# A change to a kernel

A Trainium2 kernel in Tile. Each change is traced through the code before it is run; then its result is given, and at the end why.

## The inputs

From the reference program:

~~~python
D_MODEL = 1024
BATCH = 1
SEQ = 256
DEPTH = 2
GRID_W = 64
CTX_LEN = 256
N_MIXERS = 2
N_A_LAYERS = (DEPTH + 1) // 2
N_B_LAYERS = DEPTH // 2
D_FF = 2816
N_MOD = 9
EPS = 1e-6
ROPE_BASE = 10000.0
Q_BLOCK = 128
NEG_INF = -1e30
A_HEADS = 8
A_HEAD_DIM = 64
A_V_DIM = 2 * A_HEAD_DIM
A_QKV_COLS = 3 * A_HEADS * A_V_DIM
A_WIDTH = A_HEADS * A_V_DIM
B_Q_HEADS = 16
B_KV_HEADS = 4
B_HEAD_DIM = 64
B_GROUP = B_Q_HEADS // B_KV_HEADS
B_QKV_COLS = (B_Q_HEADS + 2 * B_KV_HEADS) * B_HEAD_DIM
B_WIDTH = B_Q_HEADS * B_HEAD_DIM
WINDOW = 128
BAND_BLOCK = 128
N_BRANCH = 4
A_HEADS_2 = 4
A_HEAD_DIM_2 = 128
A_WIDTH_2 = A_HEADS_2 * A_HEAD_DIM_2
IDX_HEADS = 4
IDX_DIM = 64
TOPK_MAX = 256
CB_WIDTH = 512
CB_CONV = 31
CC_WIDTH = 512
CC_CONV = 3
SB_HEADS = 4
SB_HEAD_DIM = 128
SB_WIDTH = SB_HEADS * SB_HEAD_DIM
FFN_CONV = 3
ROPE_THETA = 500000.0
ROT_FRACTION_DIV = 4
BLOCK_Q = 128
NORM_EPS = 1e-6
N_IN = sum(SPLIT_SIZES)
_drawn_inputs = setup_inputs
def setup_inputs(seed=0):
    out = dict(first_inputs(seed))
    for name, value in second_inputs(seed + 1).items():
        if name != "x":
            out[name + "_2"] = value
    return out
def setup_inputs(seed=0):
    import zlib
    import numpy as np
    out = dict(_drawn_inputs(seed))
    spreads = {}
    factors = {'b_q_gain': 6.836,
     'b_k_gain': 6.495,
     'b_sink': 8.0,
     'g_qa_2': 7.305,
     'g_ka_2': 6.951,
     'g_kidx_2': 3.006,
     'cb_conv_b_2': 2.858,
     'cb_ln_b_2': 5.791}
    for name, (base, spread) in spreads.items():
        noise = np.random.default_rng([zlib.crc32(name.encode()), seed]).standard_normal(out[name].shape)
        drawn = base * np.exp(spread * noise) if base else spread * noise
        out[name] = __import__('jax').numpy.asarray(drawn.astype(out[name].dtype))
    for name, factor in factors.items():
        out[name] = (out[name] * factor).astype(out[name].dtype)
    return out
~~~

## The kernel

This version passes the check below. Parts that the changes do not touch are left out, as marked.

~~~python
import math
from contextlib import ExitStack, contextmanager
import numpy as np
import concourse.bass as bass
import concourse.tile as tile
from concourse import mybir
from concourse._compat import with_exitstack
F32 = mybir.dt.float32
F32R = mybir.dt.float32r
I32 = mybir.dt.int32
AF = mybir.ActivationFunctionType
OP = mybir.AluOpType
AX = mybir.AxisListType
D = 1024
NC = 8
L = 256
DFF = 2816
NH = DFF // 128
EPS = 1e-6
NEG = -1e30
LAM_INIT = 0.8 - 0.6 * math.exp(-0.3 * 0)
W_IN_AQ, W_IN_AK, W_IN_AV = 0, 512, 1024
W_IN_IDX = 1536
W_IN_GA, W_IN_GB = 1860, 2372
W_IN_CB, W_IN_CC, W_IN_CX = 2884, 3396, 3908
W_IN_SQ, W_IN_SK, W_IN_SV = 4420, 4932, 5444
W_IN_GATE = 5956
ALL = [getattr(mybir.EngineType, e) for e in ("DVE", "Activation", "PE", "SP")]
# ... lines 29 to 33 left out
C_ID, C_COS, C_SIN, C_BAND, C_TRI, C_NEG, C_INV = 0, 128, 256, 384, 640, 768, 896
C_COLS = 896 + 24
def shape_constants():
# ... lines 37 to 57 left out
    return t
class Act:
    def __init__(s, room, n, T):
        s.per = 1024 // T
        m = (n + s.per - 1) // s.per
        s.hi = [room((128, s.per, T), F32R) for _ in range(m)]
        s.lo = [room((128, s.per, T), F32R) for _ in range(m)]
    def pair(s, k, sl=slice(None)):
        i, j = divmod(k, s.per)
        return s.hi[i][:, j, sl], s.lo[i][:, j, sl]
class Net:
    def __init__(s, ctx, tc, A, out):
        s.tc, s.nc, s.A, s.out = tc, tc.nc, A, out
        s.n = 0
        pool = lambda name, bufs, **k: ctx.enter_context(tc.tile_pool(name=name, bufs=bufs, **k))
        s.cp = pool("const", 1)
        s.rp = pool("raw", 3)
        s.wp = pool("wparts", 4)
        s.hp = pool("h", 8)
        s.tp = pool("tmp", 4)
        s.sp = pool("small", 8)
        s.mp = pool("misc", 2)
        s.pp = pool("psum", 4, space=bass.MemoryType.PSUM)
        s.late = ExitStack()
        s.cls = "m"
        s.turns = True
        s.bg, s.seen, s.turn, s.every = [], [None, None], 0, 1
    @contextmanager
    def side(s, cls):
        was, s.cls = s.cls, cls
        yield
        s.cls = was
    @contextmanager
    def phase(s, big, tp=1, ts=1, tu=1, **more):
        with s.tc.tile_pool(name=s.nm("phase"), bufs=1) as s.ph:
            s.bufs = dict(big=big, tp=tp, ts=ts, tu=tu, **more)
            yield
            assert not s.bg or all(c == "m" for _, c in s.bg)
    def nm(s, p):
        s.n += 1
        return f"{p}{s.n}"
    def const(s, shape, dt=F32, name="c"):
        n = s.nm(name)
        return s.cp.tile(shape, dt, name=n, tag=n)
    def room(s, tag):
        return lambda shape, dt=F32: s.ph.tile(list(shape), dt, name=s.nm(tag), tag=tag, bufs=s.bufs[tag])
    def big(s, shape, dt=F32):
        return s.room("big")(shape, dt)
    def tmp(s, shape=(128, 512), dt=F32):
        if s.cls == "m":
            return s.tp.tile(list(shape), dt, name=s.nm("tmp"), tag="tm")
        return s.room("t" + s.cls)(shape, dt)
    def small(s, shape, dt=F32):
        return s.sp.tile(list(shape), dt, name=s.nm("sm"), tag="s" + s.cls, bufs=8)
    def ps(s, shape=(128, 512), cls=None):
        cls = cls or s.cls
        return s.pp.tile(list(shape), F32, name=s.nm("ps"), tag="p" + cls, bufs=dict(m=3, p=1, s=2, u=2)[cls])
    def hact(s, n, T):
        return Act(lambda shape, dt: s.hp.tile(list(shape), dt, name=s.nm("h"), tag="h"), n, T)
    def act(s, n, T):
        return Act(s.big, n, T)
    def beside(s, gen, cls="s"):
        s.bg.append((gen, cls))
        return gen
    @contextmanager
    def behind(s, *engines):
        left, found = set(engines), []
        for ins in reversed(s.nc.cur_bb.bb.instructions):
            if not left:
                break
            if ins.engine in left:
                left.remove(ins.engine)
                found.append(ins)
        with ExitStack() as stack:
            for ins in found:
                stack.enter_context(s.tc.issue_after(ins))
            yield
    def pinned(s, gen, *engines):
        while True:
            with s.behind(*engines):
                if next(gen, s) is s:
                    return
            yield
    def step(s, i=0):
        gen, cls = s.bg.pop(i)
        with s.side(cls):
            if next(gen, s) is not s:
                s.bg.insert(len(s.bg) if s.turns else i, (gen, cls))
    def pause(s):
        for _ in range(4):
            yield
    def pump(s):
        s.turn += 1
        for mine in (False, True):
            at = [i for i, (_, cls) in enumerate(s.bg) if (cls == "p") == mine]
            if at and not (mine and s.turn % s.every):
                s.step(at[0])
    def finish(s, gen, until=lambda: False):
        while not until():
            at = [i for i, (g, _) in enumerate(s.bg) if g is gen]
            if not at:
                return
            s.step(at[0])
    def raw(s, src):
        shape = list(src.shape)
        t = s.rp.tile(shape, F32, name=s.nm("raw"), tag="raw")
        s.nc.sync.dma_start(t, src)
        return t
    def wparts(s, view):
        shape = list(view.shape)
        hi = s.wp.tile(shape, F32R, name=s.nm("whi"), tag="whi")
        lo = s.wp.tile(shape, F32R, name=s.nm("wlo"), tag="wlo")
        s.nc.scalar.activation(hi, view, AF.Copy)
        s.nc.vector.tensor_tensor(lo, view, hi.bitcast(F32), OP.subtract)
        return hi, lo
    def mm3(s, o, a, b, first, last):
        mm = s.nc.tensor.matmul
        mm(o, a[0], b[0], start=first, stop=False)
        mm(o, a[0], b[1], start=False, stop=False)
        mm(o, a[1], b[0], start=False, stop=last)
    def split_sb(s, dst, src):
        hi, lo = dst
        s.nc.scalar.activation(hi, src, AF.Copy)
        s.nc.vector.tensor_tensor(lo, src, hi.bitcast(F32), OP.subtract)
    def weights(s, w, row0, K, col0, ncols):
        step, pstep = 2048 // K, 1024 // K
        for c0 in range(0, ncols, step):
            n = min(step, ncols - c0)
            raw = s.raw(w[row0:row0 + 128 * K, col0 + c0:col0 + c0 + n].rearrange("(k p) n -> p k n", p=128))
            for p0 in range(0, n, pstep):
                yield (c0 + p0,) + s.wparts(raw[:, :, p0:min(p0 + pstep, n)])
    def lin_t(s, w, row0, K, col0, ncols, x, T, cb):
        for c0, hi, lo in s.weights(w, row0, K, col0, ncols):
            for j in range(hi.shape[2] // 128):
                o = s.ps((128, T))
                js = slice(j * 128, (j + 1) * 128)
                for k in range(K):
                    s.mm3(o, (hi[:, k, js], lo[:, k, js]), x.pair(k), k == 0, k == K - 1)
                cb(c0 // 128 + j, o)
                s.pump()
# ... lines 198 to 200 left out
        def run(i, st):
            if i == len(parts):
                parts.append(next(come))
            if i not in o:
                o[i] = s.ps((128, 2 * L))
            sl = slice(st * L, (st + 1) * L)
            _, hi, lo = parts[i]
            for k in range(NC):
                s.mm3(o[i][:, sl], (hi[:, k, :], lo[:, k, :]), x.pair(k, sl), k == 0, k == NC - 1)
            if not st:
                (on_u if i > 1 else on_g)(i % 2, o[i])
            s.pump()
# ... lines 213 to 219 left out
        pair = [lambda sl, a=a, k=k: a.pair(k, sl) for a, n in x for k in range(n)]
        gen = iter(())
# ... lines 222 to 237 left out
    def drain(s, gen):
        for _ in gen:
            pass
    def lin_n(s, x, groups, *jobs, between=()):
        parts, outs = [], []
        for w, col0, ncols, _ in jobs:
            kk = 2048 // ncols if ncols in (256, 512) else 4
            kp = kk // 2
            views = []
            for k0 in range(0, NC, kk):
                raw = s.raw(w[128 * k0:128 * (k0 + kk), col0:col0 + ncols].rearrange("(k p) n -> p k n", p=128))
                for kq in range(0, kk, kp):
                    views.append((k0 + kq, raw[:, kq:kq + kp, :]))
            parts.append(views)
            outs.append({})
        def run(i, g, ti, k0, hi, lo):
            if g not in outs[i]:
                outs[i][g] = s.ps((128, len(groups[g]), jobs[i][2]))
            mm, o, t = s.nc.tensor.matmul, outs[i][g][:, ti, :], groups[g][ti]
            for j in range(hi.shape[1]):
                k = k0 + j
                a = x.pair(k, slice(t * 128, (t + 1) * 128))
                mm(o, a[0], hi[:, j, :], start=k == 0, stop=False)
                mm(o, a[0], lo[:, j, :], start=False, stop=False)
                mm(o, a[1], hi[:, j, :], start=False, stop=k == NC - 1)
        def done(i):
            with s.side("p"):
                jobs[i][3]([outs[i][g] for g in range(len(groups))])
            for g in groups:
                for _ in g:
                    s.pump()
        if all(len(g) == 1 for g in groups):
            for i in range(len(jobs)):
                for k0, v in parts[i]:
                    hi, lo = s.wparts(v)
                    for g in range(len(groups)):
                        run(i, g, 0, k0, hi, lo)
                done(i)
            return
        ready = [[(k0,) + s.wparts(v) for k0, v in p] for p in parts]
        for g in range(len(groups)):
            if g == 1:
                s.drain(between)
            for i in range(len(jobs)):
                for ti in range(len(groups[g])):
                    for part in ready[i]:
                        run(i, g, ti, *part)
                if g == len(groups) - 1:
                    done(i)
    def rsqrt(s, m, n):
        v = s.nc.vector
        y, a = s.small((128, n)), s.small((128, n))
        yi = y.bitcast(I32)
        v.tensor_scalar(yi, m.bitcast(I32), 1, None, op0=OP.logical_shift_right)
        v.tensor_scalar(yi, yi, -1.0, float(0x5F3759DF), op0=OP.mult, op1=OP.add)
        for _ in range(3):
            v.tensor_tensor(a, y, y, OP.mult)
            v.scalar_tensor_tensor(a, a, -0.5, m, op0=OP.mult, op1=OP.mult)
            v.scalar_tensor_tensor(y, a, 1.5, y, op0=OP.add, op1=OP.mult)
        return y
    def mean_eps(s, src, n, scale=1.0):
        m = s.small((128, n))
        s.nc.vector.tensor_scalar(m, src, scale, EPS, op0=OP.mult, op1=OP.add)
        return m
    def col_sums(s, src, w, more=None):
        o = s.ps((128, 2, 2), "s")
        for t in range(2):
            sl = slice(t * 128, (t + 1) * 128)
            s.nc.tensor.matmul(o[:, t, :], src[:, sl], w, start=True, stop=more is None)
            if more is not None:
                s.nc.tensor.matmul(o[:, t, :], more[:, sl], w, start=False, stop=True)
        return o[:, :, 0]
    def row_bcast(s, y):
        o = s.ps((128, L), "s")
        for t in range(2):
            s.nc.tensor.transpose(o[:, t * 128:(t + 1) * 128], y[:, t:t + 1].to_broadcast([128, 128]), s.ident)
        return o
    def square_sums(s, src, n, w):
        acc = s.mp.tile([128, L], F32, name=s.nm("acc"), tag="acc")
        for c in range(n - 1):
            q = acc if c == 0 else s.tmp((128, L))
            s.nc.scalar.activation(q, src(c), AF.Square)
            if c:
                s.nc.vector.tensor_tensor(acc, acc, q, OP.add)
        q = s.tmp((128, L))
        s.nc.scalar.activation(q, src(n - 1), AF.Square)
        return s.col_sums(acc, w, q)
    def watch(s, st):
        s.seen[st] = []
    def see(s, st, c):
        if s.seen[st] is None:
            return
        first = not s.seen[st]
        q = s.mp.tile([128, L], F32, name=s.nm("acc"), tag="acc") if first else s.tmp((128, L))
        s.nc.scalar.activation(q, s.X[st][:, c, :], AF.Square)
        if len(s.seen[st]) == 2:
            acc, last = s.seen[st]
            s.nc.vector.tensor_tensor(acc, acc, last, OP.add)
            s.seen[st].pop()
        s.seen[st].append(q)
    def x_rstd(s, st):
        if s.seen[st] is None:
            s.watch(st)
            for c in range(NC):
                s.see(st, c)
        sums = s.col_sums(s.seen[st][0], s.mean_d, s.seen[st][1])
        s.seen[st] = None
        return s.rsqrt(s.mean_eps(sums, 2), 2)
# ... lines 346 to 360 left out
    def norm_begun(s, *a):
        gen = s.norm_mod(*a)
        next(gen)
        return gen
    def norm_gain(s, g):
        v = s.nc.vector
        raw, h = s.hact(NC, L), s.hact(NC, L)
# ... lines 368 to 373 left out
        r = s.mp.tile([128, 2], F32, name=s.nm("rstd"), tag="rstd")
        v.tensor_copy(r, y)
        rp = s.row_bcast(y)
        rb = s.mp.tile([128, L], F32, name=s.nm("rb"), tag="rb")
        s.nc.scalar.activation(rb, rp, AF.Copy)
        def scaled():
            for c in range(NC):
                t = s.tmp((128, L))
                v.scalar_tensor_tensor(t, s.X[0][:, c, :], g[:, c:c + 1], rb, op0=OP.mult, op1=OP.mult)
                s.split_sb(h.pair(c), t)
                yield
        return raw, r, rb, h, s.beside(scaled(), "m")
    def add_gated(s, l, j):
        def add(m, o, st):
            s.mod_ready(l, j)
            x = s.X[st][:, m, :]
            s.nc.vector.scalar_tensor_tensor(x, o, s.mods[l][:, j * 8 + m, st:st + 1], x, op0=OP.mult, op1=OP.add)
            s.see(st, m)
        return add
    def by_stream(s, T, add):
        def cb(m, o):
            for st in range(T // L):
                add(m, o[:, st * L:(st + 1) * L], st)
        return cb
    def add_plain(s, m, o, scale=1.0):
        x = s.X[0][:, m, :]
        s.nc.vector.scalar_tensor_tensor(x, o, scale, x, op0=OP.mult, op1=OP.add)
        s.see(0, m)
    def ffn(s, first, h, more, T, wg, gcol, wu, ucol, wo, pre, mul, cb, tail=None):
        groups = [[0, 1]] + [list(range(a, a + 4)) for a in range(2, NH, 4)]
        last = None
# ... lines 405 to 410 left out
                def on_g(j, o):
                    got[j] = pre(g[c0 + j], o, head)
                def on_u(j, o):
                    t = s.tmp((128, T))
                    mul(t, got[j], o, head)
                    s.split_sb(a.pair(c0 + j), t)
# ... lines 417 to 431 left out
    def silu_t(s, c, o, head):
        t = s.tmp((128, o.shape[1]))
        s.nc.scalar.activation(t, o, AF.Silu)
        return t
    def mul_t(s, dst, g, u, head):
        s.nc.vector.tensor_tensor(dst, g, u, OP.mult)
    def ffn_mod(s, h, ready, T, l, j, wi, wo, after=None):
        add = s.add_gated(l, j + 2)
        nxt = tail = None
        if after:
            nxt = s.hact(NC, T)
            tail = add, lambda: s.norm_mod(nxt, 1, *after)
        with s.phase(big=8):
            s.ffn(h, h, ready, T, wi, 0, wi, DFF, wo, s.silu_t, s.mul_t, s.by_stream(T, add), tail)
        return nxt, after and s.norm_begun(nxt, 0, *after)
    def load_rows(s, items):
        total = sum(a.shape[0] for _, a in items)
        store = s.const((128, total), name="cols")
        at = 0
# ... lines 451 to 466 left out
        at = 0
        for cur, n in batches:
            st = s.mp.tile([128, 128], F32, name=s.nm("rows"), tag="rows")
# ... lines 470 to 477 left out
    def bcast_rows(s, name, ap, n, t=None):
        if t is None:
            t = s.const((128, n), name=name)
        s.nc.sync.dma_start(t, bass.AP(tensor=ap.tensor, offset=ap.offset, ap=[[0, 128], [1, n]]))
        return t
    def setup(s):
        nc, A, v = s.nc, s.A, s.nc.vector
        s.col, s.half, s.gain, s.rope = {}, {}, {}, {}
        s.K = s.const((128, C_COLS), name="K")
        nc.sync.dma_start(s.K[:, C_ID:C_COS], A["consts"][:, C_ID:C_COS])
        s.ident = s.K[:, C_ID:C_ID + 128]
        xp = s.late.enter_context(s.tc.tile_pool(name="xctx", bufs=1))
        s.X = [s.const((128, NC, L), name="X"), xp.tile([128, NC, L], F32, name="Xc")]
# ... lines 491 to 499 left out
        for _ in rows:
# ... lines 501 to 508 left out
    def load_x(s):
        nc, A = s.nc, s.A
        for _ in range(2):
            next(s.ada_gen[0])
        tiles = []
        for st, name in ((1, "ctx"), (0, "x")):
            for t in range(2):
                raw = s.wp.tile([128, D], F32, name=s.nm("x"), tag="whi")
# ... lines 517 to 519 left out
        for _ in s.late_rows[0]:
            pass
        for st, raw in ((1, tiles[:2]), (0, tiles[2:])):
# ... lines 523 to 528 left out
    def store_x(s):
        nc = s.nc
        ot = [s.rp.tile([128, D], F32, name=s.nm("raw"), tag="raw") for _ in range(2)]
        for c in range(0, NC, 4):
            for t in range(2):
                o = s.ps((128, 4, 128))
                for cc in range(4):
                    nc.tensor.transpose(o[:, cc, :], s.X[0][:, c + cc, t * 128:(t + 1) * 128], s.ident)
                nc.vector.tensor_copy(ot[t][:, c * 128:(c + 4) * 128], o.rearrange("p c q -> p (c q)"))
                nc.sync.dma_start(s.out[0, t * 128:(t + 1) * 128, c * 128:(c + 4) * 128],
                                  ot[t][:, c * 128:(c + 4) * 128])
    def ada(s, l):
        nc, w = s.nc, s.A["ada_w"][l]
        mod, bias = s.mods[l], s.col[f"ada_b{l}"]
        for G in range(5):
            n = 2048 if G < 4 else 1024
            q = n // 4
            kk = 2048 // n
            o = s.ps((128, q))
            for k0 in range(0, NC, kk):
                raw = s.raw(w[128 * k0:128 * (k0 + kk), 2048 * G:2048 * G + n].rearrange("(k p) n -> p k n", p=128))
                for kj in range(kk):
                    k = k0 + kj
                    for j in range(4):
                        nc.tensor.matmul(o[32 * j:32 * j + 32, :], s.csil[:, k, :], raw[:, kj, j * q:(j + 1) * q],
                                         start=k == 0, stop=k == NC - 1)
                for _ in range(2 if G > 1 or l else 1):
                    yield
            t = s.tmp((128, q))
            nc.vector.tensor_copy(t, o)
            if G or l:
                yield
            nb = q // 128
            o2 = s.ps((128, nb, 128))
            for b in range(nb):
                nc.tensor.transpose(o2[:, b, :], t[:, b * 128:(b + 1) * 128], s.ident)
            nj = n // 128
            dst = mod[:, 16 * G:16 * G + nj, :].rearrange("p (j b) t -> p b j t", b=nb)
            b_ap = bias[:, 16 * G:16 * G + nj].rearrange("p (j b) -> p b j", b=nb)
            for st in range(2):
                nc.vector.tensor_tensor(dst[:, :, :, st], o2.rearrange("p b (j q) -> p b j q", q=32)[:, :, :, st],
                                        b_ap, OP.add)
            for jm in range(2 * G, min(2 * G + 2, 9)):
                mv = mod[:, 8 * jm:8 * jm + 8, :]
                if jm % 3 == 1:
# ... lines 574 to 578 left out
    def mod_ready(s, l, j):
        while s.ada_at[l] <= j // 2:
            with s.side("m"):
                next(s.ada_gen[l])
    def head_tables(s):
# ... lines 584 to 586 left out
        for m in "ab":
            for x in "qk":
                key = m + x
                g = s.bcast_rows("g" + key, A[f"{m}_{x}_gain"], 64)
                if x == "q":
                    v.tensor_scalar(g, g, 64 ** -0.5, None, op0=OP.mult)
                c = s.const((128, 2, 64), name="rc")
                sn = s.const((128, 2, 64), name="rs")
                v.tensor_tensor(c, cos, g[:, None, :].to_broadcast([128, 2, 64]), OP.mult)
                g3 = g.rearrange("p (a b n) -> p a b n", a=2, b=2)
                for t in range(2):
# ... lines 598 to 600 left out
                                           op0=OP.mult, op1=OP.mult)
                    v.tensor_tensor(d4[:, :, 1, :], s4[:, :, 1, :], g3[:, :, 0, :], OP.mult)
                s.rope[key] = (c, sn)
                s.gain[key] = g
                yield
        s.sink = s.bcast_rows("sink", A["b_sink"], 16)
        lv = s.bcast_rows("lam", A["a_lambda"], 256, s.mp.tile([128, 256], F32, name="lam", tag="rb"))
        pr = s.mp.tile([128, 2, 64], F32, name="lamp", tag="rows")
        l4 = lv.rearrange("p (a b n) -> p a b n", a=2, b=2)
        v.tensor_tensor(pr, l4[:, :, 0, :], l4[:, :, 1, :], OP.mult)
        e = s.const((128, 2), name="lame")
        v.tensor_reduce(e, pr, axis=AX.X, op=OP.add)
        nc.scalar.activation(e, e, AF.Exp)
        s.neg_lam = s.const((128, 1), name="nlam")
        v.scalar_tensor_tensor(s.neg_lam, e[:, 1:2], -LAM_INIT, e[:, 0:1], op0=OP.add, op1=OP.subtract)
        s.subln = s.const((128, 1), name="subln")
        v.tensor_scalar(s.subln, s.col["subln"], 1.0 - LAM_INIT, None, op0=OP.mult)
    def head_norm(s, banks, nh, dh, r=None):
        v = s.nc.vector
        n = len(banks) * nh
        ss = s.small((128, n))
        for i, b in enumerate(banks):
            q = s.tmp((128, nh, dh))
            s.nc.scalar.activation(q, b, AF.Square)
            v.tensor_reduce(ss[:, i * nh:(i + 1) * nh], q, axis=AX.X, op=OP.add)
        if r is None:
            y = s.rsqrt(s.mean_eps(ss, n, 1.0 / dh), n)
        else:
            r2, m = s.small((128, len(banks))), s.small((128, n))
            v.scalar_tensor_tensor(r2, r, 1.0 / dh, r, op0=OP.mult, op1=OP.mult)
            for i in range(len(banks)):
                sl = slice(i * nh, (i + 1) * nh)
                v.tensor_scalar(m[:, sl], ss[:, sl], r2[:, i:i + 1], EPS, op0=OP.mult, op1=OP.add)
            y = s.rsqrt(m, n)
# ... lines 635 to 638 left out
    def unload(s, bank):
        x = s.tmp((128, 2, 4, 64))
        s.nc.scalar.activation(x, bank.rearrange("p t (h d) -> p t h d", d=64), AF.Copy)
        return x
    def scale_heads(s, x, r):
        x = x.rearrange("p t h d -> p (t h) d")
        s.nc.vector.tensor_tensor(x, x, r[:, :, None].to_broadcast([128, 8, 64]), OP.mult)
    def rope_lat(s, x, key, out):
        v = s.nc.vector
        c, sn = s.rope[key]
        u = s.tmp((128, 2, 4, 64))
        for t in range(2):
# ... lines 651 to 657 left out
            v.tensor_tensor(out(t), u[:, t], x[:, t], OP.add)
    def gain_ctx(s, x, key, out):
        for t in range(2):
            s.nc.vector.tensor_tensor(out(t), x[:, t], s.gain[key][:, None, :].to_broadcast([128, 4, 64]), OP.mult)
    def mixer_a(s, h, ready, after):
        nc, A, v = s.nc, s.A, s.nc.vector
        w, wo = A["a_w_qkv"][0], A["a_w_o"][0]
        add = s.add_gated(0, 5)
        G = [[2, 3], [0, 1]]
        gens = []
        def done(pr):
            for gen in gens[pr][:2]:
                s.finish(gen)
            return gens[pr][2]
        def out(pr):
            oact = done(pr)
            s.lin_t(wo, 256 * pr, 2, 0, D, oact, 512, s.by_stream(512, add))
# ... lines 675 to 696 left out
            def on_v(outs):
                for i, st in enumerate((1, 0)):
                    nc.scalar.activation(vt[:, 2 * st:2 * st + 2, :], outs[i], AF.Copy)
# ... lines 700 to 708 left out
        for gen, g in zip(gens[3], got):
            s.finish(gen, lambda: g)
        nxt = s.hact(NC, 512)
        def mid():
            gen = s.beside(s.norm_mod(nxt, 1, *after), "m")
            done(3)
            s.finish(gen)
            return iter(())
        s.lin_split(wo, 256 * 3, 2, [(gens[3][2], 2)], add, mid)
        return nxt, s.norm_begun(nxt, 0, *after)
    def attend_a(s, hh, qt, kt, vt, oact, got):
        nc, v = s.nc, s.nc.vector
        hi, lo = oact.pair(hh)
        for st, nk, kb in ((1, 256, L), (0, 512, 0)):
            os = s.room("o" + s.cls)((128, 2, 128))
            for qi in (2 * st, 2 * st + 1):
                mx, sm, f = s.small((128, 2)), s.small((128, 2)), s.small((128, 2))
                S = [s.ps() for _ in range(2)]
                if st:
                    pb = s.tmp((128, 2, 256))
                    P = [pb[:, c, :] for c in range(2)]
                else:
                    P = [s.tmp() for _ in range(2)]
# ... lines 732 to 745 left out
                for j in range(nk // 128):
                    nc.tensor.transpose(pt[:, j * 128:(j + 1) * 128], a[:, j * 128:(j + 1) * 128], s.ident)
                at = s.tmp((128, nk))
                nc.scalar.activation(at, pt, AF.Copy)
                for j in range(nk // 128):
                    nc.tensor.matmul(po, at[:, j * 128:(j + 1) * 128], vt[:, kb // 128 + j, hh * 128:(hh + 1) * 128],
                                     start=j == 0, stop=j == nk // 128 - 1)
                nc.scalar.activation(os[:, qi - 2 * st, :], po, AF.Copy, scale=f[:, 0:1])
                yield
            q = s.tmp((128, 2, 128))
            nc.scalar.activation(q, os, AF.Square)
            ss = s.small((128, 2))
            v.tensor_reduce(ss, q, axis=AX.X, op=OP.add)
            y = s.rsqrt(s.mean_eps(ss, 2, 1.0 / 128), 2)
            v.tensor_tensor(q, os, y[:, :, None].to_broadcast([128, 2, 128]), OP.mult)
            pt = s.ps((128, 256))
            for qi in range(2):
                nc.tensor.transpose(pt[:, qi * 128:(qi + 1) * 128], q[:, qi, :], s.ident)
            sl = slice(st * L, (st + 1) * L)
            nc.scalar.activation(hi[:, sl], pt, AF.Copy, scale=s.subln)
            v.scalar_tensor_tensor(lo[:, sl], pt, s.subln, hi[:, sl].bitcast(F32), op0=OP.mult, op1=OP.subtract)
            got.append(st)
            yield
    def mixer_b(s, h, ready):
        nc, A, v = s.nc, s.A, s.nc.vector
        w, wo = A["b_w_qkv"][0], A["b_w_o"][0]
        G = [[2, 3], [0, 1]]
        kz = [[s.big((128, 2, 512)) for _ in range(2)] for _ in range(2)]
        for i in range(2):
            nc.gpsimd.memset(kz[0][i][64:128], 0.0)
            nc.gpsimd.memset(kz[1][i][0:64], 0.0)
        vt = s.big((128, 4, 256))
        def on_k(outs):
            xs = [s.unload(o) for o in outs]
            rs = s.head_norm([y.rearrange("p t h d -> p (t h) d") for y in xs], 8, 64)
            for i, st in enumerate((1, 0)):
                kd = [s.tmp((128, 4, 2, 64)) for _ in range(2)]
                s.scale_heads(xs[i], rs[i])
                (s.gain_ctx if st else s.rope_lat)(xs[i], "bk", lambda t: kd[t][:, :, 0, :])
                for t in range(2):
                    nc.scalar.activation(kd[t][:, :, 1, :], kd[t][:, :, 0, :], AF.Copy)
                    o = s.ps((128, 4, 128))
                    for g in range(4):
                        nc.tensor.transpose(o[:, g, :], kd[t][:, g].rearrange("p u d -> p (u d)"), s.ident)
                    sl = slice(st * L + t * 128, st * L + (t + 1) * 128)
                    for i2 in range(2):
                        nc.scalar.activation(kz[0][i2][0:64, :, sl], o[0:64, 2 * i2:2 * i2 + 2, :], AF.Copy)
                        nc.vector.tensor_copy(kz[1][i2][64:128, :, sl], o[64:128, 2 * i2:2 * i2 + 2, :])
        def on_v(outs):
            for i, st in enumerate((1, 0)):
                nc.scalar.activation(vt[:, 2 * st:2 * st + 2, :], outs[i], AF.Copy)
        s.lin_n(h, G, (w, D, 256, on_k), (w, D + 256, 256, on_v), between=ready)
        oact = s.act(8, L)
        gens = []
        for g in range(4):
            got = {}
            def on_q(outs):
                x = s.unload(outs[0])
                s.scale_heads(x, s.head_norm([x.rearrange("p t h d -> p (t h) d")], 8, 64)[0])
                s.rope_lat(x, "bq", lambda t: x[:, t])
                o = s.ps((128, 2, 2, 128))
                for cc in range(2):
                    for t in range(2):
                        nc.tensor.transpose(o[:, cc, t, :],
                                            x[:, t, 2 * cc:2 * cc + 2, :].rearrange("p h d -> p (h d)"), s.ident)
                qt = s.room("qt")((128, 2, 256))
                nc.scalar.activation(qt, o.rearrange("p c t q -> p c (t q)"), AF.Copy)
                got["q"] = qt
            for gen in gens[g - 2] if g > 1 else ():
                s.finish(gen)
            s.lin_n(h, [[0, 1]], (w, 256 * g, 256, on_q))
            gens.append([s.beside(s.attend_b(g, cc, got["q"], kz, vt, oact), "su"[cc]) for cc in range(2)])
        while s.bg:
            s.pump()
        s.watch(0)
        s.lin_t(wo, 0, NC, 0, D, oact, L, s.by_stream(L, s.add_gated(1, 5)))
    def attend_b(s, g, cc, qt, kz, vt, oact):
        nc, v = s.nc, s.nc.vector
        for hf in range(2):
            hd = 4 * g + 2 * cc + hf
            at = s.room("at")((128, 4, 256))
            banks = [s.ps() for _ in range(2)]
            for qi in range(2):
                sc = banks[qi]
                nc.tensor.matmul(sc, qt[:, cc, qi * 128:(qi + 1) * 128], kz[hf][g // 2][:, g % 2, :],
                                 start=True, stop=True)
                far = sc[:, 128 * (1 - qi):128 * (2 - qi)]
                v.tensor_tensor(far, far, s.K[:, C_BAND + 128 * qi:C_BAND + 128 * (qi + 1)], OP.add)
                m, sm = s.small((128, 2)), s.small((128, 2))
                v.tensor_reduce(m[:, 0:1], sc, axis=AX.X, op=OP.max)
                v.tensor_scalar(m[:, 1:2], m[:, 0:1], s.sink[:, hd:hd + 1], -1.0, op0=OP.max, op1=OP.mult)
                p = s.tmp()
                nc.scalar.activation(p, sc, AF.Exp, bias=m[:, 1:2], accum_out=sm[:, 0:1])
                nc.scalar.activation(sm[:, 1:2], s.sink[:, hd:hd + 1], AF.Exp, bias=m[:, 1:2])
                v.tensor_tensor(sm[:, 0:1], sm[:, 0:1], sm[:, 1:2], OP.add)
                v.reciprocal(sm[:, 1:2], sm[:, 0:1])
                if hf:
                    nc.scalar.activation(p, p, AF.Copy, scale=sm[:, 1:2])
                else:
                    v.tensor_scalar(p, p, sm[:, 1:2], None, op0=OP.mult)
                for j in range(4):
                    nc.tensor.transpose(sc[:, j * 128:(j + 1) * 128], p[:, j * 128:(j + 1) * 128], s.ident)
                nc.scalar.activation(at[:, :, qi * 128:(qi + 1) * 128], sc.rearrange("p (j q) -> p j q", j=4), AF.Copy)
                yield
            hs = slice(64 * hf, 64 * hf + 64)
            po = banks[0][hs, 0:256]
            for j in range(4):
                nc.tensor.matmul(po, vt[:, j, g * 64:(g + 1) * 64], at[:, j, :], start=j == 0, stop=j == 3)
            hi, lo = oact.pair(2 * g + cc)
            s.split_sb((hi[hs], lo[hs]), po)
            yield
    def setup2(s):
        nc, A, v = s.nc, s.A, s.nc.vector
        r = lambda ap: ap.rearrange("(n p) -> n p", p=128)
        r2 = lambda ap: ap.rearrange("j (n p) -> (j n) p", p=128)
        for l in range(2):
            yield from s.load_rows([(f"{k}{l}", r(A[k + "_2"][l])) for k in
                                    ("g_mix", "g_ffn", "cb_conv_b", "cb_ln_g", "cb_ln_b", "b_gate")]
                                   + [(f"{k}{l}", r2(A[k + "_2"][l])) for k in
                                      ("cc_conv_w", "cb_conv_w", "ffn_conv_w")])
            for k in (f"b_gate{l}", f"cb_conv_w{l}"):
                v.tensor_scalar(s.col[k], s.col[k], 0.5, None, op0=OP.mult)
                s.half[k] = s.col[k]
            yield
        for l in range(2):
            for k, n in (("g_qa", 128), ("g_ka", 128), ("g_kidx", 64)):
                s.gain[f"{k}{l}"] = s.bcast_rows(f"{k}{l}", A[k + "_2"][l], n)
            g = s.gain[f"g_qa{l}"]
            v.tensor_scalar(g, g, 128 ** -0.5, None, op0=OP.mult)
        yield
        s.rope2_tables()
    def conv_rooms(s):
        s.late.close()
        up = s.late.enter_context(s.tc.tile_pool(name="conv", bufs=1))
        s.U = up.tile([128, 4, 30 + L], F32, name="U")
        s.U2 = up.tile([128, 4, 2 + L], F32, name="U2")
        s.nc.gpsimd.memset(s.U[:, :, 0:30], 0.0)
        s.nc.gpsimd.memset(s.U2[:, :, 0:2], 0.0)
    def rope2_tables(s):
# ... lines 885 to 932 left out
    def dsa(s, l, x0, r):
        nc, v, w = s.nc, s.nc.vector, s.A["w_in_2"][l]
        G = [[0], [1]]
        got = {}
        def on_idx(outs):
            x = s.big((128, 2, 6, 64))
            wi = s.mp.tile([128, 2, 4], F32, name=s.nm("wi"), tag="wi")
# ... lines 940 to 980 left out
        def on_v(outs):
            vt = s.big((128, 2, 512))
            for t in range(2):
                nc.scalar.activation(vt[:, t, :], outs[t][:, 0, :], AF.Copy, scale=r[:, t:t + 1])
            got["v"] = vt
# ... lines 986 to 989 left out
    def attend_dsa(s, got):
        nc, v = s.nc, s.nc.vector
        qt, kt, vt = got["q"], got["k"], got["v"]
# ... lines 993 to 995 left out
        oact = got["o"] = s.act(4, L)
        for t in range(2):
# ... lines 998 to 1031 left out
            yield
    def select_mask(s, t, qi, ki, wi, masks):
        nc, v = s.nc, s.nc.vector
        nk = 128 * (t + 1)
# ... lines 1036 to 1065 left out
        def on_b(m, o):
            sg[m] = s.tmp((128, L))
            nc.scalar.activation(sg[m], o, AF.Tanh, scale=0.5)
        def on_a(m, o):
            v.scalar_tensor_tensor(s.U[:, m, 30:30 + L], sg[m], 1.0, o, op0=OP.add, op1=OP.mult)
# ... lines 1071 to 1073 left out
        got = {}
# ... lines 1075 to 1077 left out
        taps, bias = s.half[f"cb_conv_w{l}"], s.col[f"cb_conv_b{l}"]
# ... lines 1079 to 1098 left out
        oact = got["o"] = s.act(4, L)
# ... lines 1100 to 1113 left out
        oact = s.act(4, L)
        gc, cv = {}, {}
        def on_c(m, o):
            gc[m] = s.tmp((128, L))
            nc.scalar.activation(gc[m], o, AF.Copy)
        def on_x(m, o):
            v.tensor_tensor(s.U2[:, m, 2:2 + L], o, gc[m], OP.mult)
            t = cv[m] = s.tmp((128, L))
            v.tensor_scalar(t, s.U2[:, m, 0:L], taps[:, m:m + 1], None, op0=OP.mult)
            for j in (1, 2):
                v.scalar_tensor_tensor(t, s.U2[:, m, j:j + L], taps[:, 4 * j + m:4 * j + m + 1], t,
                                       op0=OP.mult, op1=OP.add)
        def on_b(m, o):
            v.tensor_tensor(cv[m], o, cv[m], OP.mult)
            s.split_sb(oact.pair(m), cv[m])
# ... lines 1129 to 1132 left out
    def stick(s, l, x0, r, h):
        nc, v, w = s.nc, s.nc.vector, s.A["w_in_2"][l]
        qs, ks = (s.hp.tile([128, 4, L], F32, name=s.nm("h"), tag="h") for _ in range(2))
        vs = s.big((128, 2, 512))
        def on_v(outs):
            for t in range(2):
                nc.scalar.activation(vs[:, t, :], outs[t][:, 0, :], AF.Copy, scale=r[:, t:t + 1])
# ... lines 1140 to 1143 left out
        got = {}
        gen = s.attend_stick(qs, ks, vs, got)
# ... lines 1146 to 1149 left out
        oact = got["o"] = s.act(4, L)
# ... lines 1151 to 1190 left out
        bias = s.half[f"b_gate{l}"]
        for half in range(2):
            sg = {}
            def on_g(m, o):
                sg[m] = s.tmp((128, L))
                i = 8 * b + 4 * half + m
                nc.scalar.activation(sg[m], o, AF.Tanh, scale=0.5, bias=bias[:, i:i + 1])
            def on_y(m, o):
                dst = merged[0][half][:, m, :]
                g = dst if b == 2 else sg[m]
                v.scalar_tensor_tensor(g, sg[m], 1.0, o, op0=OP.add, op1=OP.mult)
                if b == 2:
                    return
                v.tensor_tensor(dst, dst, sg[m], OP.add)
                if merged[1]:
                    s.split_sb(merged[1].pair(4 * half + m), dst)
# ... lines 1207 to 1226 left out
        def mul(dst, g, u, head):
            v.tensor_tensor(dst, g, u, OP.mult)
            if head:
                v.tensor_tensor(dst, dst, rb, OP.mult)
        return pre, mul
    def layer2(s, l):
        A = s.A
        x0, r, _, h, more = s.norm_gain(s.col[f"g_mix{l}"])
        with s.phase(big=12, tp=2, ts=3, tu=3, msk=2, qi=2):
            ga, oa = s.dsa(l, x0, r)
            stick = s.stick(l, x0, r, h)
            next(stick)
            s.finish(more)
            gb, ob = s.conv_b(l, h)
            gd, od = next(stick)
            merged = [[s.hp.tile([128, 4, L], F32, name=s.nm("h"), tag="h") for _ in range(2)], None]
            s.branch(l, 2, h, A["w_oc_2"][l], None, dict(o=s.conv_c(l, h)), merged)
            s.branch(l, 0, h, A["w_oa_2"][l], ga, oa, merged)
            s.branch(l, 3, h, A["w_od_2"][l], gd, od, merged)
            merged[1] = s.act(NC, L)
            s.branch(l, 1, h, A["w_ob_2"][l], gb, ob, merged)
            s.watch(0)
            s.lin_t(A["w_merge_2"][l], 0, NC, 0, D, merged[1], L, lambda m, o: s.add_plain(m, o, 0.5))
            x0, _, rb, h, more = s.norm_gain(s.col[f"g_ffn{l}"])
        with s.phase(big=8, gp=3):
            s.ffn(x0, h, more, L, A["w_ffn_gate_2"][l], 0, A["w_ffn_up_2"][l], 0, A["w_ffn_down_2"][l],
                  *s.conv_pre(l, rb), s.add_plain)
    def run(s):
        A = s.A
# ... lines 1256 to 1259 left out
        for _ in range(3):
            next(s.ada_gen[0])
        ready = [s.norm_begun(h, st, 0, 0) for st in (0, 1)]
        s.mod_ready(0, 1)
        s.beside(s.ada_gen[0], "m")
        tables = s.beside(s.pinned(s.head_tables(), *ALL), "m")
        more = s.beside(s.pinned(s.late_rows[1], *ALL), "m")
        h, lat = s.ffn_mod(h, ready, 512, 0, 0, A["ffn_pre_wi"][0], A["ffn_pre_wo"][0], (0, 3))
        s.finish(more)
        s.finish(tables)
        s.finish(s.ada_gen[0])
        yield "pre0"
        s.beside(s.ada_gen[1], "m")
        with s.phase(big=6, tp=4, ts=3, tu=3, oa=4, os=2, ou=2):
            h, lat = s.mixer_a(h, lat, (0, 6))
        yield "mixa"
        h, lat = s.ffn_mod(h, (lat, ()), 512, 0, 6, A["ffn_post_wi"][0], A["ffn_post_wo"][0], (1, 0))
        yield "post0"
        more = s.beside(s.pinned(s.setup2(), *ALL), "m")
        h, lat = s.ffn_mod(h, (lat, ()), 512, 1, 0, A["ffn_pre_wi"][1], A["ffn_pre_wo"][1], (1, 3))
        s.finish(more)
        s.finish(s.ada_gen[1])
        yield "pre1"
        with s.phase(big=9, tp=5, ts=2, tu=2, qt=2, at=3):
            s.mixer_b(h, lat)
        yield "mixb"
        h = s.hact(NC, L)
        s.drain(s.norm_mod(h, 0, 1, 6))
        s.ffn_mod(h, None, L, 1, 6, A["ffn_post_wi"][1], A["ffn_post_wo"][1])
        yield "post1"
        s.conv_rooms()
        s.turns = False
        s.layer2(0)
        yield "l20"
        s.layer2(1)
        yield "l21"
@with_exitstack
def tile_kernel(ctx: ExitStack, tc: tile.TileContext, A: dict, out: bass.AP):
    net = Net(ctx, tc, A, out)
    for _ in net.run():
        pass
    net.store_x()
    net.late.close()
_INS = ['x', 'c', 'ctx', 'c_ctx', 'ada_w', 'ada_b', 'ffn_pre_wi', 'ffn_pre_wo', 'ffn_post_wi', 'ffn_post_wo',
# ... lines 1304 to 1307 left out
def kernel(**inputs):
    import concourse.bacc as _bacc
    from concourse.bass_utils import run_bass_kernel_spmd as _run
    nc = _bacc.Bacc("TRN2", target_bir_lowering=False, num_devices=1)
    arrays, A = {}, {}
    given = {name: np.ascontiguousarray(inputs[name]) for name in _INS}
    given["consts"] = shape_constants()
    for name, a in given.items():
        arrays[f"in_{name}_dram"] = a
        A[name] = nc.dram_tensor(f"in_{name}_dram", a.shape, mybir.dt.from_np(a.dtype), kind="ExternalInput").ap()
    out = nc.dram_tensor("out_0_dram", (1, L, D), F32, kind="ExternalOutput").ap()
# ... lines 1319 to 1323 left out
~~~

## The check

Each version is built for the chip and then run in the instruction-level simulator with its race detector on. The run must end, and the outputs must be finite and agree with the reference within bounds. A version can fail by a data race, a semaphore race, a deadlock, NaN or inf, wrong values, a read of memory that it has not written, or a refusal by the build. The simulator fills memory that was never written with NaN and refuses most reads of bytes that still belong to an earlier tile. Tile gives a tile its slot at its first write; tiles of one tag take their slots in the order in which the code first writes them, while other ready work may be reordered; a deadlock over slots is found when the kernel is built.

## Change 1, to the kernel above

~~~diff
--- before.py
+++ after.py
@@ -8,6 +8,7 @@
 F32 = mybir.dt.float32
 F32R = mybir.dt.float32r
 I32 = mybir.dt.int32
+BF16 = mybir.dt.bfloat16
 AF = mybir.ActivationFunctionType
 OP = mybir.AluOpType
 AX = mybir.AxisListType
@@ -80,7 +81,7 @@
         s.pp = pool("psum", 4, space=bass.MemoryType.PSUM)
         s.late = ExitStack()
         s.cls = "m"
-        s.turns = True
+        s.turns, s.went = "each", {}
         s.bg, s.seen, s.turn, s.every = [], [None, None], 0, 1
     @contextmanager
     def side(s, cls):
@@ -142,16 +143,21 @@
         gen, cls = s.bg.pop(i)
         with s.side(cls):
             if next(gen, s) is not s:
-                s.bg.insert(len(s.bg) if s.turns else i, (gen, cls))
+                s.bg.insert(len(s.bg) if s.turns == "each" else i, (gen, cls))
     def pause(s):
         for _ in range(4):
             yield
     def pump(s):
         s.turn += 1
         for mine in (False, True):
-            at = [i for i, (_, cls) in enumerate(s.bg) if (cls == "p") == mine]
-            if at and not (mine and s.turn % s.every):
-                s.step(at[0])
+            first = {}
+            for i, (_, cls) in enumerate(s.bg):
+                if (cls == "p") == mine:
+                    first.setdefault(cls if s.turns == "class" else mine, i)
+            if first and not (mine and s.turn % s.every):
+                cls = min(first, key=lambda c: s.went.get(c, 0))
+                s.went[cls] = s.turn
+                s.step(first[cls])
     def finish(s, gen, until=lambda: False):
         while not until():
             at = [i for i, (g, _) in enumerate(s.bg) if g is gen]
@@ -552,7 +558,7 @@
                     for j in range(4):
                         nc.tensor.matmul(o[32 * j:32 * j + 32, :], s.csil[:, k, :], raw[:, kj, j * q:(j + 1) * q],
                                          start=k == 0, stop=k == NC - 1)
-                for _ in range(2 if G > 1 or l else 1):
+                for _ in range(2 if l else 2 if G > 1 else 1):
                     yield
             t = s.tmp((128, q))
             nc.vector.tensor_copy(t, o)
@@ -604,6 +610,11 @@
                 s.gain[key] = g
                 yield
         s.sink = s.bcast_rows("sink", A["b_sink"], 16)
+        s.neg_sink = s.const((128, 16), name="nsink")
+        v.tensor_scalar(s.neg_sink, s.sink, -1.0, None, op0=OP.mult)
+        s.ident16, s.band16 = s.const((128, 128), BF16, name="id16"), s.const((128, 256), BF16, name="band16")
+        v.tensor_copy(s.ident16, s.ident)
+        v.tensor_copy(s.band16, s.K[:, C_BAND:C_BAND + 256])
         lv = s.bcast_rows("lam", A["a_lambda"], 256, s.mp.tile([128, 256], F32, name="lam", tag="rb"))
         pr = s.mp.tile([128, 2, 64], F32, name="lamp", tag="rows")
         l4 = lv.rearrange("p (a b n) -> p a b n", a=2, b=2)
@@ -770,10 +781,7 @@
         nc, A, v = s.nc, s.A, s.nc.vector
         w, wo = A["b_w_qkv"][0], A["b_w_o"][0]
         G = [[2, 3], [0, 1]]
-        kz = [[s.big((128, 2, 512)) for _ in range(2)] for _ in range(2)]
-        for i in range(2):
-            nc.gpsimd.memset(kz[0][i][64:128], 0.0)
-            nc.gpsimd.memset(kz[1][i][0:64], 0.0)
+        kt = [s.big((128, 2, 512)) for _ in range(2)]
         vt = s.big((128, 4, 256))
         def on_k(outs):
             xs = [s.unload(o) for o in outs]
@@ -789,14 +797,14 @@
                         nc.tensor.transpose(o[:, g, :], kd[t][:, g].rearrange("p u d -> p (u d)"), s.ident)
                     sl = slice(st * L + t * 128, st * L + (t + 1) * 128)
                     for i2 in range(2):
-                        nc.scalar.activation(kz[0][i2][0:64, :, sl], o[0:64, 2 * i2:2 * i2 + 2, :], AF.Copy)
-                        nc.vector.tensor_copy(kz[1][i2][64:128, :, sl], o[64:128, 2 * i2:2 * i2 + 2, :])
+                        nc.scalar.activation(kt[i2][:, :, sl], o[:, 2 * i2:2 * i2 + 2, :], AF.Copy)
         def on_v(outs):
             for i, st in enumerate((1, 0)):
                 nc.scalar.activation(vt[:, 2 * st:2 * st + 2, :], outs[i], AF.Copy)
         s.lin_n(h, G, (w, D, 256, on_k), (w, D + 256, 256, on_v), between=ready)
         oact = s.act(8, L)
         gens = []
+        s.turns = "class"
         for g in range(4):
             got = {}
             def on_q(outs):
@@ -814,46 +822,55 @@
             for gen in gens[g - 2] if g > 1 else ():
                 s.finish(gen)
             s.lin_n(h, [[0, 1]], (w, 256 * g, 256, on_q))
-            gens.append([s.beside(s.attend_b(g, cc, got["q"], kz, vt, oact), "su"[cc]) for cc in range(2)])
+            gens.append([s.beside(s.attend_b(g, cc, got["q"], kt, vt, oact), "su"[cc]) for cc in range(2)])
         while s.bg:
             s.pump()
         s.watch(0)
         s.lin_t(wo, 0, NC, 0, D, oact, L, s.by_stream(L, s.add_gated(1, 5)))
-    def attend_b(s, g, cc, qt, kz, vt, oact):
+    def attend_b(s, g, cc, qt, kt, vt, oact):
         nc, v = s.nc, s.nc.vector
-        for hf in range(2):
-            hd = 4 * g + 2 * cc + hf
-            at = s.room("at")((128, 4, 256))
-            banks = [s.ps() for _ in range(2)]
-            for qi in range(2):
-                sc = banks[qi]
-                nc.tensor.matmul(sc, qt[:, cc, qi * 128:(qi + 1) * 128], kz[hf][g // 2][:, g % 2, :],
-                                 start=True, stop=True)
-                far = sc[:, 128 * (1 - qi):128 * (2 - qi)]
-                v.tensor_tensor(far, far, s.K[:, C_BAND + 128 * qi:C_BAND + 128 * (qi + 1)], OP.add)
-                m, sm = s.small((128, 2)), s.small((128, 2))
-                v.tensor_reduce(m[:, 0:1], sc, axis=AX.X, op=OP.max)
-                v.tensor_scalar(m[:, 1:2], m[:, 0:1], s.sink[:, hd:hd + 1], -1.0, op0=OP.max, op1=OP.mult)
-                p = s.tmp()
-                nc.scalar.activation(p, sc, AF.Exp, bias=m[:, 1:2], accum_out=sm[:, 0:1])
-                nc.scalar.activation(sm[:, 1:2], s.sink[:, hd:hd + 1], AF.Exp, bias=m[:, 1:2])
-                v.tensor_tensor(sm[:, 0:1], sm[:, 0:1], sm[:, 1:2], OP.add)
-                v.reciprocal(sm[:, 1:2], sm[:, 0:1])
+        h0 = 4 * g + 2 * cc
+        os = s.room("o" + s.cls)((128, 2, 2, 64))
+        for qi in range(2):
+            S = [s.ps() for _ in range(2)]
+            P = [s.tmp() for _ in range(2)]
+            m, sm, f = s.small((128, 2)), s.small((128, 4)), s.small((128, 2))
+            for hf in range(2):
+                hs = slice(64 * hf, 64 * hf + 64)
+                nc.tensor.matmul(S[hf], qt[hs, cc, qi * 128:(qi + 1) * 128], kt[g // 2][hs, g % 2, :],
+                                 start=True, stop=False)
+            for hf in range(2):
+                nc.tensor.matmul(S[hf][:, 128 * (1 - qi):128 * (2 - qi)], s.ident16,
+                                 s.band16[:, 128 * qi:128 * (qi + 1)], start=False, stop=True)
+            for hf in range(2):
+                v.tensor_reduce(m[:, hf:hf + 1], S[hf], axis=AX.X, op=OP.max, negate=True)
+                v.tensor_tensor(m[:, hf:hf + 1], m[:, hf:hf + 1], s.neg_sink[:, h0 + hf:h0 + hf + 1],
+                                OP.min)
+                nc.scalar.activation(P[hf], S[hf], AF.Exp, bias=m[:, hf:hf + 1], accum_out=sm[:, hf:hf + 1])
+            v.tensor_tensor(sm[:, 2:4], s.sink[:, h0:h0 + 2], m, OP.add)
+            nc.scalar.activation(sm[:, 2:4], sm[:, 2:4], AF.Exp)
+            yield
+            v.tensor_tensor(f, sm[:, 0:2], sm[:, 2:4], OP.add)
+            v.reciprocal(f, f)
+            for hf in range(2):
+                for j in range(4):
+                    nc.tensor.transpose(S[hf][:, j * 128:(j + 1) * 128], P[hf][:, j * 128:(j + 1) * 128], s.ident)
                 if hf:
-                    nc.scalar.activation(p, p, AF.Copy, scale=sm[:, 1:2])
+                    v.tensor_copy(P[hf], S[hf])
                 else:
-                    v.tensor_scalar(p, p, sm[:, 1:2], None, op0=OP.mult)
+                    nc.scalar.activation(P[hf], S[hf], AF.Copy)
+            for hf in range(2):
+                po = S[hf][:, 0:64]
                 for j in range(4):
-                    nc.tensor.transpose(sc[:, j * 128:(j + 1) * 128], p[:, j * 128:(j + 1) * 128], s.ident)
-                nc.scalar.activation(at[:, :, qi * 128:(qi + 1) * 128], sc.rearrange("p (j q) -> p j q", j=4), AF.Copy)
-                yield
-            hs = slice(64 * hf, 64 * hf + 64)
-            po = banks[0][hs, 0:256]
-            for j in range(4):
-                nc.tensor.matmul(po, vt[:, j, g * 64:(g + 1) * 64], at[:, j, :], start=j == 0, stop=j == 3)
-            hi, lo = oact.pair(2 * g + cc)
-            s.split_sb((hi[hs], lo[hs]), po)
+                    nc.tensor.matmul(po, P[hf][:, j * 128:(j + 1) * 128], vt[:, j, g * 64:(g + 1) * 64],
+                                     start=j == 0, stop=j == 3)
+                nc.scalar.activation(os[:, qi, hf], po, AF.Copy, scale=f[:, hf:hf + 1])
             yield
+        po = s.ps((128, 256))
+        for qi in range(2):
+            nc.tensor.transpose(po[:, qi * 128:(qi + 1) * 128], os[:, qi].rearrange("p h d -> p (h d)"), s.ident)
+        s.split_sb(oact.pair(2 * g + cc), po)
+        yield
     def setup2(s):
         nc, A, v = s.nc, s.A, s.nc.vector
         r = lambda ap: ap.rearrange("(n p) -> n p", p=128)
@@ -1280,7 +1297,7 @@
         s.finish(more)
         s.finish(s.ada_gen[1])
         yield "pre1"
-        with s.phase(big=9, tp=5, ts=2, tu=2, qt=2, at=3):
+        with s.phase(big=7, tp=5, ts=2, tu=2, qt=2, os=2, ou=2):
             s.mixer_b(h, lat)
         yield "mixb"
         h = s.hact(NC, L)
@@ -1288,7 +1305,7 @@
         s.ffn_mod(h, None, L, 1, 6, A["ffn_post_wi"][1], A["ffn_post_wo"][1])
         yield "post1"
         s.conv_rooms()
-        s.turns = False
+        s.turns = None
         s.layer2(0)
         yield "l20"
         s.layer2(1)
~~~

### Trace

1. Hunks in order.
   - `BF16` is named.
   - `s.turns` becomes a string and `s.went` a dict; `pump` chooses by class when `s.turns` is "class", and `step` compares it with "each".
   - The yield count in `ada` is rewritten.
   - `head_tables` adds four constant tiles' worth of writes: `neg_sink` (64 B), `ident16` (256 B) and `band16` (512 B), plus their fills.
   - `mixer_b` replaces four `kz` tiles and their memsets by two `kt`, and sets `s.turns = "class"`.
   - `attend_b` is rewritten: tags `ps`/`pu`, `ts`/`tu`, small, and `os`/`ou`.
   - The mixer_b phase goes to `big=7 … os=2, ou=2` without `at`.
   - Later `s.turns = None`.

2. Scheduling outside "class". With "each", `first` has one key `mine`, holding the first matching index, so `s.step(first[cls])` steps the old `at[0]`, and `step` appends at the end. With None it reinserts at `i`, as False did. In `ada`, `2 if l else 2 if G > 1 else 1` gives 2 for l=1, 2 for G>1, else 1, which equals the old expression.

3. Scheduling in "class". After g=1 is queued, `bg` can be s0, u0, s1, u1. `setdefault` keeps the earliest index per class, and `step` puts an unfinished generator back at `i`. Hence s1 does not start before s0 ends. At g=2, `finish` runs `gens[0]`, whose members stand at the head of their class; at g=3 it runs `gens[1]` likewise. Could two generators of one class hold slots of one tag at once? No: each class is first in, first out. `went.get(c, 0)` only alternates s and u.

4. PSUM slots: tags m 3, p 1, s 2, u 2, eight banks. Generator s0 takes two S tiles for qi=0, both of 2 KiB. For qi=1 two more are first written after every qi=0 use has been emitted. The final `po = s.ps((128, 256))` takes the slot of S[0], whose last reader is the copy into `os`. The following generator then takes S[1]'s slot and po's. No slot waits on an instruction emitted later. `col_sums` and `row_bcast` also use class s, but the norm is drained through `between=ready` in the k/v `lin_n`, before any attention generator exists.

5. SBUF slots. P takes two of `ts=2` per qi, and the next P pair is written after the po matmuls of the former. Small tiles are three per qi against 8. `os` is one per generator against 2. `qt` has 2 buffers, and the g=2 write follows `finish` of gens[0]. Class p's `tp=5` is not touched.

6. `big`: kt 2, vt 1, and `s.act(8, L)` with per=4 gives 2 hi and 2 lo, so 2+1+4=7, equal to `big=7`. Each is 4096 B. The phase loses 8 KiB of big and 12 KiB of `at` and gains 4 KiB of `os`/`ou`. Constants grow by 832 B before padding; the total cannot be formed from the printed lines.

7. Is every byte of `kt` written before a read, now that the memsets are gone? `kd[t]` holds each head twice (`u`=2), so `o[:, g, :]` carries k on partitions 0–63 and again on 64–127. `kt[i2][:, :, sl]` copies all 128 partitions, heads 2·i2 and 2·i2+1, over four 128-column slices. Full coverage. `qt` has head 2cc on 0–63 and 2cc+1 on 64–127, so `qt[hs]` and `kt[g // 2][hs, g % 2, :]` share partitions and pick the right head.

8. Row tiles. The score matmuls use K=64 at partition 0 and at partition 64, and can overlap. The Trainium skill's PSUM page says different row tiles must not write one bank together. These write S[0] and S[1], two tiles and so two banks. The band matmul then writes S[0] with K=128. That needs every row group, the ones in use included, and the tensor engine page has matmuls start and complete in program order. So nothing in the printed lines lets it run beside the K=64 matmul on disjoint rows.

9. Accumulation. `start=True` over all 512 columns clears the bank's bits and sets them on its columns; the band matmul with `start=False` lands on 128 of these and adds. For qi=0 that is columns 128:256 with band 0:128; for qi=1 columns 0:128 with band 128:256, as the removed `far` add had it. `stop` comes only on the 128-column part, but the PSUM page measures `last_mm` as having no effect on hardware, so on the chip the other 384 columns are readable sums. Both band operands are bf16 and the output is fp32.

10. Does bf16 spoil the mask? Identity values 0 and 1 are exact. -1e30 is in bf16's range and stays near -1e30, which exp sends to 0; its products with 0 are zero, not NaN. `shape_constants` is left out, so that the band holds only 0 and NEG cannot be read; the removed lines used it as an additive mask. `head_tables` also reads K; the DMA filling the columns past `C_COS` is among unprinted lines of `load_x`, and `load_x` precedes these generators.

11. Softmax. `tensor_reduce(..., negate=True)` gives -max, and min with -sink gives -max(max, sink), the old bias. Exp writes P and its sums to sm[:, 0:2]. sm[:, 2:4] is sink+m, then exp; f is the sum's reciprocal. The vector–scalar round trips are Tile's tracked dependencies. Whether the builder takes `negate` is not shown by a printed line.

12. Second half, after the yield. Four fp32 transposes overwrite S[hf] once the exp and reduce have read it. The copy puts key-major weights in P[hf] after the transposes read P. Then `po = S[hf][:, 0:64]` is written after that copy read S. For j=0..3, lhsT is [128 keys, 128 queries] and rhs is `vt[:, j, g*64:…]`, so po is [queries, 64]. vt's block j and kt's columns j·128 are the same keys. `scale=f[:, hf:hf+1]` is per query, so late normalisation is equal algebra.

13. `os[:, qi, hf]` fills [128, 2, 2, 64] entirely. Each transpose turns (h d) into partitions, head hf on 64·hf, matching what the old code wrote to `hi[hs]`. `split_sb` has one PSUM tensor input on VectorE; ScalarE and VectorE reads of that bank are serialised by Tile within a tensor.

14. Names: `neg_sink`, `ident16`, `band16` are assigned at the end of `head_tables`, and `s.finish(tables)` precedes mixer_b. `mixer_b` alone calls `attend_b`, with `kt`. No printed line still asks for `room("at")`. In the phase, `o`+cls gives `os` or `ou`, both listed.

15. Weighing. The riskiest new access is the band matmul adding into a bank whose group was opened by a K=64 matmul; full row use with the PE's program order closes it, and separate S tiles close the pair of K=64 matmuls. What remains is the unseen space total and the `negate` keyword. The forecast is that the version passes.

Verdict before the run: it passes the check (chance of passing: 86 in 100).

### Result

The version passed the check.

## Why change 1 passed

A near version deadlocked:

~~~text
DeadlockException: Deadlock detected!
Tile whi2277_13958 (needed by I-13960, InstActivation from kernel.py::171) is waiting for a slot of tag 'whi' of pool 'wparts' (bufs=4); all of that tag's slots are held by whi2259_13824, whi2263_13856, whi2268_13890, whi2272_13923.
Tile raw2323_14221 (needed by I-14222, InstDMACopy from kernel.py::165) is waiting for a slot of tag 'raw' of pool 'raw' (bufs=3); all of that tag's slots are held by raw2276_13956, raw2285_14024, raw2314_14157.
Tile ps2226_13594 (needed by I-13601, InstMatmult from kernel.py::834) is waiting for a slot of tag 'ps' of pool 'psum' (bufs=2); all of that tag's slots are held by ps2211_13555, ps2212_13556.
[cut]
~~~

From that version to this one:

~~~diff
--- before.py
+++ after.py
@@ -82,5 +82,5 @@
         s.late = ExitStack()
         s.cls = "m"
-        s.turns = True
+        s.turns, s.went = "each", {}
         s.bg, s.seen, s.turn, s.every = [], [None, None], 0, 1
     @contextmanager
@@ -144,5 +144,5 @@
         with s.side(cls):
             if next(gen, s) is not s:
-                s.bg.insert(len(s.bg) if s.turns else i, (gen, cls))
+                s.bg.insert(len(s.bg) if s.turns == "each" else i, (gen, cls))
     def pause(s):
         for _ in range(4):
@@ -151,7 +151,12 @@
         s.turn += 1
         for mine in (False, True):
-            at = [i for i, (_, cls) in enumerate(s.bg) if (cls == "p") == mine]
-            if at and not (mine and s.turn % s.every):
-                s.step(at[0])
+            first = {}
+            for i, (_, cls) in enumerate(s.bg):
+                if (cls == "p") == mine:
+                    first.setdefault(cls if s.turns == "class" else mine, i)
+            if first and not (mine and s.turn % s.every):
+                cls = min(first, key=lambda c: s.went.get(c, 0))
+                s.went[cls] = s.turn
+                s.step(first[cls])
     def finish(s, gen, until=lambda: False):
         while not until():
@@ -554,5 +559,5 @@
                         nc.tensor.matmul(o[32 * j:32 * j + 32, :], s.csil[:, k, :], raw[:, kj, j * q:(j + 1) * q],
                                          start=k == 0, stop=k == NC - 1)
-                for _ in range(2 if G > 1 or l else 1):
+                for _ in range(2 if l else 2 if G > 1 else 1):
                     yield
             t = s.tmp((128, q))
@@ -800,4 +805,5 @@
         oact = s.act(8, L)
         gens = []
+        s.turns = "class"
         for g in range(4):
             got = {}
@@ -1300,5 +1306,5 @@
         yield "post1"
         s.conv_rooms()
-        s.turns = False
+        s.turns = None
         s.layer2(0)
         yield "l20"
~~~

The fragile place is `attend_b`'s first `yield`: a paused generator still owns its class's two PSUM slots `S`, and `f` gets its first write only on resuming. Two generators of one class must therefore never alternate. In the passing version `first.setdefault(cls if s.turns == "class" else mine, i)` picks the oldest of a class, `s.turns = "class"` switches that on, and `step` reinserts an unfinished generator at `i`.

The near version rotated all of them. In the final `while s.bg` loop the order becomes: g=2's second half, g=3's first half, then g=2's qi=1. Counting names fits: a class-s start takes ps2211, ps2212, two tmp and three small (to 2217), the class-u start takes eight (2218 to 2225), and ps2226 is the older generator's next `S`. The message names ps2211 and ps2212 as holders.

Release needs the copy with `scale=f[:, hf:hf+1]`. The holder's `f` is likely the closing edge: it shares a tag with the waiting generator's `m` and `sm`, which the code writes first, and first writes within a tag keep code order. The cut message does not name that edge. The whi and raw waits are likely downstream. The deciding rule comes from the check text and message, with the code's order. That deadlock gives no program for a chip.

The trace in hindsight. The forecast was right; step 3 decided it, with step 4 resting on it: one class runs first in, first out, so no `S` pair waits on a younger generator. Step 5 counted the small tiles without noting that `f` is first written after the `yield`, which is likely what makes alternation fatal.

Step 1 is false: "four constant tiles' worth"; the code makes three, `neg_sink`, `ident16` and `band16` (64 + 256 + 512 = 832 B).

Steps 6, 10 and 11 left doubts: total space, the unseen band constants and `negate`. The pass settles that the build accepts the space and the keyword and that values agree in the simulator. Step 8's overlap of row tiles on a chip was not run.

To carry over. When a generator holds every slot of a PSUM tag across a yield, check that the scheduler cannot start or resume another generator of the same class before it finishes, and look for tiles of a shared tag first written after that yield.
